# Moving the low-part split of the feed-forward output weights from the Vector engine to GpSimd, with a second semaphore for it

A Trainium2 kernel in raw Bass, reviewed for correctness before it was run.

## The reference

~~~python
import jax
import jax.numpy as jnp
from jax import lax
import numpy as np
D_MODEL = 1024
BATCH = 1
SEQ = 128
DEPTH = 4
DEC_BATCH = 1
DEC_SEQ = 256
PAST_LEN = 128
GRID_W = 64
N_MIXERS = 3
N_ATTN_LAYERS = (DEPTH + 2) // 3
N_CONV_LAYERS = (DEPTH + 1) // 3
N_HGRN_LAYERS = DEPTH // 3
N_MOD = 9
N_NORMS = 6
D_FF = 2816
FFN_RES = 0.5
ATTN_HEADS = 16
ATTN_KV_HEADS = 4
ATTN_GROUPS = ATTN_HEADS // ATTN_KV_HEADS
HEAD_DIM = 64
ATTN_DIM = ATTN_HEADS * HEAD_DIM
WINDOW = 128
BLOCK = 128
ATTN_SCALE = HEAD_DIM ** -0.5
ROPE_BASE = 10000.0
ROPE_PAIRS_PER_AXIS = HEAD_DIM // 4
CONV_WIDTH = 3
HGRN_HEADS = 8
HGRN_DK = 128
HGRN_DV = D_MODEL // HGRN_HEADS
HGRN_FD = HGRN_HEADS * HGRN_DK
CHUNK = 16
EPS = 1e-6
kernel_name = 'hybrid_diffusion_prefix_trunk_step'
def rmsnorm(x, g):
    xf = x.astype(jnp.float32)
    y = xf * lax.rsqrt(jnp.mean(xf * xf, axis=-1, keepdims=True) + EPS)
    return y.astype(x.dtype) * g
def modulate(x, shift, scale):
    return x * (1 + scale) + shift
def adaln(cond, w, b):
    m = jax.nn.silu(cond) @ w + b
    return [t[:, None, :] for t in jnp.split(m, N_MOD, axis=-1)]
def ffn_sublayer(x, shift, scale, gate, g_pre, g_post, w_in, w_out):
    h = modulate(rmsnorm(x, g_pre), shift, scale)
    a, b = jnp.split(h @ w_in, 2, axis=-1)
    h = (jax.nn.silu(a) * b) @ w_out
    return x + FFN_RES * gate * rmsnorm(h, g_post)
def axial_rope(L):
    rows = L // GRID_W
    row = jnp.repeat(jnp.arange(rows), GRID_W).astype(jnp.float32)
    col = jnp.tile(jnp.arange(GRID_W), rows).astype(jnp.float32)
    inv = ROPE_BASE ** (-jnp.arange(ROPE_PAIRS_PER_AXIS, dtype=jnp.float32) / ROPE_PAIRS_PER_AXIS)
    ang = jnp.concatenate([row[:, None] * inv, col[:, None] * inv], axis=-1)
    return jnp.cos(ang), jnp.sin(ang)
def apply_rope(x, cos, sin):
    x1, x2 = jnp.split(x, 2, axis=-1)
    c = cos[None, :, None, :]
    s = sin[None, :, None, :]
    return jnp.concatenate([x1 * c - x2 * s, x1 * s + x2 * c], axis=-1).astype(x.dtype)
def attn_project(h, w_qkv):
    B, L, _ = h.shape
    q, k, v = jnp.split(h @ w_qkv, [ATTN_DIM, ATTN_DIM + ATTN_KV_HEADS * HEAD_DIM], axis=-1)
    return (q.reshape(B, L, ATTN_HEADS, HEAD_DIM),
            k.reshape(B, L, ATTN_KV_HEADS, HEAD_DIM),
            v.reshape(B, L, ATTN_KV_HEADS, HEAD_DIM))
def sink_logits(sink, shape):
    s = sink.astype(jnp.float32).reshape(ATTN_KV_HEADS, ATTN_GROUPS)
    s = s.reshape((1,) * (len(shape) - 4) + (ATTN_KV_HEADS, ATTN_GROUPS, 1, 1))
    return jnp.broadcast_to(s, shape[:-1] + (1,))
def attn_context(h, w_qkv, w_o, sink):
    B, L, _ = h.shape
    q, k, v = attn_project(h, w_qkv)
    nqb = L // BLOCK
    qb = jnp.moveaxis(q.reshape(B, nqb, BLOCK, ATTN_KV_HEADS, ATTN_GROUPS, HEAD_DIM), 1, 0)
    def block(qi):
        s = jnp.einsum('bqkgd,bskd->bkgqs', qi, k).astype(jnp.float32) * ATTN_SCALE
        p = jax.nn.softmax(jnp.concatenate([s, sink_logits(sink, s.shape)], axis=-1), axis=-1)
        return jnp.einsum('bkgqs,bskd->bqkgd', p[..., :-1].astype(v.dtype), v)
    o = jnp.moveaxis(lax.map(block, qb), 0, 1).reshape(B, L, ATTN_DIM)
    return o @ w_o, k, v
def attn_latent(h, w_qkv, w_o, sink, k_ctx, v_ctx):
    B, L, _ = h.shape
    q, k, v = attn_project(h, w_qkv)
    cos, sin = axial_rope(L)
    q = apply_rope(q, cos, sin)
    k = apply_rope(k, cos, sin)
    nb = L // BLOCK
    qb = q.reshape(B, nb, BLOCK, ATTN_KV_HEADS, ATTN_GROUPS, HEAD_DIM)
    def band(t):
        tp = jnp.pad(t, ((0, 0), (BLOCK, BLOCK), (0, 0), (0, 0))).reshape(B, nb + 2, BLOCK, ATTN_KV_HEADS, HEAD_DIM)
        return jnp.concatenate([tp[:, :-2], tp[:, 1:-1], tp[:, 2:]], axis=2)
    kb, vb = band(k), band(v)
    n_band = 3 * BLOCK
    qi = jnp.arange(BLOCK)[:, None]
    u = jnp.arange(n_band)[None, :]
    in_window = jnp.abs(qi + BLOCK - u) <= WINDOW
    kpos = (jnp.arange(nb)[:, None] - 1) * BLOCK + jnp.arange(n_band)[None, :]
    in_range = (kpos >= 0) & (kpos < L)
    mask = in_window[None] & in_range[:, None, :]
    s_lat = jnp.einsum('bnqkgd,bnskd->bnkgqs', qb, kb).astype(jnp.float32) * ATTN_SCALE
    s_lat = jnp.where(mask[None, :, None, None], s_lat, -jnp.inf)
    s_ctx = jnp.einsum('bnqkgd,bskd->bnkgqs', qb, k_ctx).astype(jnp.float32) * ATTN_SCALE
    logits = jnp.concatenate([s_lat, s_ctx, sink_logits(sink, s_lat.shape)], axis=-1)
    p = jax.nn.softmax(logits, axis=-1).astype(v.dtype)
    o = (jnp.einsum('bnkgqs,bnskd->bnqkgd', p[..., :n_band], vb)
         + jnp.einsum('bnkgqs,bskd->bnqkgd', p[..., n_band:-1], v_ctx))
    return o.reshape(B, L, ATTN_DIM) @ w_o
def short_conv(h, w_in, cw, cb, w_out):
    L = h.shape[1]
    bg, cg, u = jnp.split(h @ w_in, 3, axis=-1)
    z = cg * u
    pad = CONV_WIDTH // 2
    zp = jnp.pad(z, ((0, 0), (pad, pad), (0, 0)))
    conv = cb + sum(zp[:, j:j + L] * cw[j] for j in range(CONV_WIDTH))
    return (bg * conv) @ w_out
def chunk_gla(q, k, v, logf, s0):
    B, L, H, _ = q.shape
    DV = v.shape[-1]
    n = L // CHUNK
    q, k, v, logf = (t.astype(jnp.float32).reshape(B, n, CHUNK, H, t.shape[-1]) for t in (q, k, v, logf))
    b = jnp.cumsum(logf, axis=2)
    tri = jnp.tril(jnp.ones((CHUNK, CHUNK), bool))
    diff = b[:, :, :, None] - b[:, :, None, :]
    decay = jnp.exp(jnp.where(tri[None, None, :, :, None, None], diff, -jnp.inf))
    scores = jnp.einsum('bnthd,bnshd,bntshd->bnhts', q, k, decay)
    o_intra = jnp.einsum('bnhts,bnshv->bnthv', scores, v)
    b_last = b[:, :, -1]
    kv = jnp.einsum('bnshd,bnshv->bnhdv', k * jnp.exp(b_last[:, :, None] - b), v)
    def step(S, xs):
        dec, kv_n = xs
        return dec[..., None] * S + kv_n, S
    S_fin, S_prev = lax.scan(step, s0.astype(jnp.float32),
                             (jnp.moveaxis(jnp.exp(b_last), 1, 0), jnp.moveaxis(kv, 1, 0)))
    S_prev = jnp.moveaxis(S_prev, 0, 1)
    o_inter = jnp.einsum('bnthd,bnhdv->bnthv', q * jnp.exp(b), S_prev)
    return (o_intra + o_inter).reshape(B, L, H, DV), S_fin
def hgrn_lower_bound(lb_param, li):
    p = jax.nn.softmax(lb_param.astype(jnp.float32), axis=0)
    return jnp.cumsum(p, axis=0)[li] - p[0]
def hgrn_mixer(h, w_in, lb_f, lb_b, norm_g, w_out, s0_f, s0_b):
    B, L, _ = h.shape
    zq, zi, zf, zb, zg = jnp.split(
        h @ w_in, [HGRN_FD, HGRN_FD + D_MODEL, 2 * HGRN_FD + D_MODEL, 3 * HGRN_FD + D_MODEL], axis=-1)
    heads = lambda t: t.reshape(B, L, HGRN_HEADS, -1)
    q = heads(jax.nn.silu(zq)) * HGRN_DK ** -0.5
    v = heads(zi)
    def gates(z, lb):
        lb = lb.reshape(HGRN_HEADS, HGRN_DK)
        f = lb + (1 - lb) * jax.nn.sigmoid(heads(z).astype(jnp.float32))
        return 1 - f, jnp.log(f)
    k_f, lf_f = gates(zf, lb_f)
    k_b, lf_b = gates(zb, lb_b)
    rev = lambda t: jnp.flip(t, axis=1)
    o_f, S_f = chunk_gla(q, k_f, v, lf_f, s0_f)
    o_b, S_b = chunk_gla(rev(q), rev(k_b), rev(v), rev(lf_b), s0_b)
    o = o_f + rev(o_b)
    o = rmsnorm(o, norm_g) * jax.nn.silu(heads(zg))
    return o.reshape(B, L, D_MODEL).astype(h.dtype) @ w_out, S_f.astype(h.dtype), S_b.astype(h.dtype)
def setup_inputs(seed: int = 0) -> dict:
    key = jax.random.key(seed)
    ks = jax.random.split(key, 24)
    nrm = lambda k, shape, s: jax.random.normal(k, shape, jnp.float32) * s
    D = D_MODEL
    qkv_dim = ATTN_DIM + 2 * ATTN_KV_HEADS * HEAD_DIM
    return {
        'x_prompt': nrm(ks[0], (BATCH, SEQ, D), 1.0),
        'x_sample': nrm(ks[1], (DEC_BATCH, DEC_SEQ, D), 1.0),
        'cache_k': nrm(ks[2], (DEC_BATCH, N_ATTN_LAYERS, PAST_LEN, ATTN_KV_HEADS, HEAD_DIM), 1.0),
        'cache_v': nrm(ks[3], (DEC_BATCH, N_ATTN_LAYERS, PAST_LEN, ATTN_KV_HEADS, HEAD_DIM), 1.0),
        'state_hgrn': nrm(ks[4], (DEC_BATCH, N_HGRN_LAYERS, 2, HGRN_HEADS, HGRN_DK, HGRN_DV), 0.5),
        'c': nrm(ks[5], (DEC_BATCH, D), 1.0),
        'c_ctx': nrm(ks[6], (D,), 1.0),
        'w_ada': nrm(ks[7], (DEPTH, D, N_MOD * D), 0.5 * D ** -0.5),
        'b_ada': nrm(ks[8], (DEPTH, N_MOD * D), 0.01),
        'norm_g': 1.0 + nrm(ks[9], (DEPTH, N_NORMS, D), 0.05),
        'w_ffn_in': nrm(ks[10], (DEPTH, 2, D, 2 * D_FF), D ** -0.5),
        'w_ffn_out': nrm(ks[11], (DEPTH, 2, D_FF, D), D_FF ** -0.5),
        'w_attn_qkv': nrm(ks[12], (N_ATTN_LAYERS, D, qkv_dim), D ** -0.5),
        'w_attn_o': nrm(ks[13], (N_ATTN_LAYERS, ATTN_DIM, D), ATTN_DIM ** -0.5),
        'attn_sink': nrm(ks[14], (N_ATTN_LAYERS, ATTN_HEADS), 1.0),
        'w_conv_in': nrm(ks[15], (N_CONV_LAYERS, D, 3 * D), D ** -0.5),
        'conv_w': nrm(ks[16], (N_CONV_LAYERS, CONV_WIDTH, D), CONV_WIDTH ** -0.5),
        'conv_b': nrm(ks[17], (N_CONV_LAYERS, D), 0.01),
        'w_conv_out': nrm(ks[18], (N_CONV_LAYERS, D, D), D ** -0.5),
        'w_hgrn_in': nrm(ks[19], (N_HGRN_LAYERS, D, 3 * HGRN_FD + 2 * D), D ** -0.5),
        'hgrn_lb': nrm(ks[20], (2, DEPTH, HGRN_FD), 1.0),
        'hgrn_norm_g': 1.0 + nrm(ks[21], (N_HGRN_LAYERS, HGRN_DV), 0.05),
        'w_hgrn_out': nrm(ks[22], (N_HGRN_LAYERS, D, D), D ** -0.5),
    }
def reference(x_prompt, x_sample, cache_k, cache_v, state_hgrn, c, c_ctx, w_ada, b_ada, norm_g,
              w_ffn_in, w_ffn_out, w_attn_qkv, w_attn_o, attn_sink, w_conv_in, conv_w, conv_b,
              w_conv_out, w_hgrn_in, hgrn_lb, hgrn_norm_g, w_hgrn_out):
    yp, ys = x_prompt, x_sample
    Bp = x_prompt.shape[0]
    Bs = x_sample.shape[0]
    new_k, new_v, new_s = [], [], []
    for li in range(DEPTH):
        kind, j = li % N_MIXERS, li // N_MIXERS
        mp = adaln(c_ctx[None, :], w_ada[li], b_ada[li])
        ms = adaln(c, w_ada[li], b_ada[li])
        g = norm_g[li]
        yp = ffn_sublayer(yp, mp[0], mp[1], mp[2], g[0], g[1], w_ffn_in[li, 0], w_ffn_out[li, 0])
        ys = ffn_sublayer(ys, ms[0], ms[1], ms[2], g[0], g[1], w_ffn_in[li, 0], w_ffn_out[li, 0])
        hp = modulate(rmsnorm(yp, g[2]), mp[3], mp[4])
        hs = modulate(rmsnorm(ys, g[2]), ms[3], ms[4])
        if kind == 0:
            op, kc, vc = attn_context(hp, w_attn_qkv[j], w_attn_o[j], attn_sink[j])
            os_ = attn_latent(hs, w_attn_qkv[j], w_attn_o[j], attn_sink[j], cache_k[:, j], cache_v[:, j])
            new_k.append(kc)
            new_v.append(vc)
        elif kind == 1:
            op = short_conv(hp, w_conv_in[j], conv_w[j], conv_b[j], w_conv_out[j])
            os_ = short_conv(hs, w_conv_in[j], conv_w[j], conv_b[j], w_conv_out[j])
        else:
            lb_f = hgrn_lower_bound(hgrn_lb[0], li)
            lb_b = hgrn_lower_bound(hgrn_lb[1], li)
            z0 = jnp.zeros((Bp, HGRN_HEADS, HGRN_DK, HGRN_DV), jnp.float32)
            op, sf, sb = hgrn_mixer(hp, w_hgrn_in[j], lb_f, lb_b, hgrn_norm_g[j], w_hgrn_out[j], z0, z0)
            os_, _, _ = hgrn_mixer(hs, w_hgrn_in[j], lb_f, lb_b, hgrn_norm_g[j], w_hgrn_out[j],
                                   state_hgrn[:, j, 0], state_hgrn[:, j, 1])
            new_s.append(jnp.stack([sf, sb], axis=1))
        yp = yp + mp[5] * rmsnorm(op, g[3])
        ys = ys + ms[5] * rmsnorm(os_, g[3])
        yp = ffn_sublayer(yp, mp[6], mp[7], mp[8], g[4], g[5], w_ffn_in[li, 1], w_ffn_out[li, 1])
        ys = ffn_sublayer(ys, ms[6], ms[7], ms[8], g[4], g[5], w_ffn_in[li, 1], w_ffn_out[li, 1])
    new_cache_k = jnp.stack(new_k, axis=1)
    new_cache_v = jnp.stack(new_v, axis=1)
    new_state_hgrn = jnp.stack(new_s, axis=1)
    return (yp, ys, new_cache_k, new_cache_v, new_state_hgrn)
_drawn_inputs = setup_inputs
def setup_inputs(seed=0):
    import zlib
    import numpy as np
    out = dict(_drawn_inputs(seed))
    spreads = {}
    factors = {'state_hgrn': 8.0, 'attn_sink': 8.0, 'conv_b': 22.205, 'hgrn_norm_g': 17.066}
    for name, (base, spread) in spreads.items():
        noise = np.random.default_rng([zlib.crc32(name.encode()), seed]).standard_normal(out[name].shape)
        drawn = base * np.exp(spread * noise) if base else spread * noise
        out[name] = jnp.asarray(drawn.astype(out[name].dtype))
    for name, factor in factors.items():
        out[name] = (out[name] * factor).astype(out[name].dtype)
    return out
~~~

## The kernel before

This version passed the check below.

Parts that the change does not touch are left out, as marked.

~~~python
from contextlib import ExitStack
import numpy as np
import concourse.bass as bass
from concourse import mybir
F32 = mybir.dt.float32
F32R = mybir.dt.float32r
I32 = mybir.dt.int32
ALU = mybir.AluOpType
ACT = mybir.ActivationFunctionType
AX_X = mybir.AxisListType.X
P = 128
D = 1024
DC = D // P
TP, TS = 128, 256
T = TP + TS
NT = T // P
DEPTH = 4
D_FF = 2816
FC = D_FF // P
N_MOD, N_NORMS = 9, 6
HEADS, KVH, HD = 16, 4, 64
EPS = 1e-6
GROUPS = ((0, TP), (TP, T))
GRID_W = 64
WINDOW = 128
HG = 8
HT = 11
SLOT = HT * P
ADA_COLS = 2 * P
LEVELS = 7
CREDIT = 4
RAW, RING, H2 = 4, 6, 4
TAIL = 4
DRAIN = 3
HGRN_KINDS = ("q", "ff", "fb", "v", "g")
HGRN_COLUMNS = ("q", "v", "ff", "fb", "g")
SLOTS = 2 * len(HGRN_KINDS)
CORE_AT = 6
# ... lines 39 to 80 left out
def build(nc, ins, outs, n_sub=12):
    W = ins
    sub_kind = ["ffn", "attn", "ffn", "ffn", "conv", "ffn", "ffn", "hgrn", "ffn", "ffn", "attn", "ffn"][:n_sub]
    N_SUB = len(sub_kind)
# ... lines 85 to 90 left out
    def at_b(f):
        return at_a(f) + 1
    def at_o(f):
        return 3 * f + 4 if f < FC - TAIL else 3 * FC - TAIL + f - (FC - TAIL)
    def ffn_blocks(s):
# ... lines 96 to 103 left out
    QKV_CHUNKS = [DC, DC + 1, 0, DC + 2, DC + 3] + list(range(1, DC))
# ... lines 105 to 128 left out
    for s in range(N_SUB):
# ... lines 130 to 139 left out
        use_end.append(list(uses))
        phases.append(mine)
        blocks += srcs
    first_block.append(len(blocks))
    def n_blocks(s):
        return first_block[s + 1] - first_block[s]
    def ffn_number(s):
        return sub_kind[:s].count("ffn")
    units_of = {0: (2, 8), 1: (8, 8), 2: (8, 13), 3: (13, 17), 4: (17, 17), 5: (17, 22), 6: (22, 26), 7: (26, 26),
                8: (26, 31), 9: (31, 36), 10: (36, 36), 11: (36, 36)}
    units_end = [units_of[s][1] for s in range(12)]
    FOLD_F = 4
    SIX = (4, 3, 3, 3, 4, 3)
    def unit_steps(s):
        u0, u1 = units_of[s]
        steps = SIX if u1 - u0 == len(SIX) else (FOLD_F,) * (u1 - u0)
        return [(u0 + i, sum(steps[:i]), n) for i, n in enumerate(steps)]
    def sums_of(s):
# ... lines 158 to 166 left out
    slab_number, fold_number, sum_number = {}, {}, {}
    for s in range(N_SUB):
        for u in range(*units_of[s]):
            for k in range(DC):
                slab_number[u, k] = len(slab_number)
                fold_number[u, k] = 2 * len(slab_number)
            sum_number[u] = len(sum_number) + 1
    def ada_src(u, k):
        return W["w_ada"][u // N_MOD, k * P:(k + 1) * P, (u % N_MOD) * D:(u % N_MOD + 1) * D]
# ... lines 176 to 203 left out
    h_end = at[0]
    raw = place("raw", [P, RAW, D], F32)
    w_hi = place("w_hi", [P, RING, D], F32R)
    w_lo = place("w_lo", [P, RING, D], F32R)
    x_at = at[0]
    at[0] += 67584
# ... lines 210 to 235 left out
    misc = place("misc", [P, 113], F32)
    CW, CB, CC, CX, LB, NG = 0, 24, 32, 40, 48, 112
    cond = place("cond", [P, DC, 32], F32)
    s_cols = place("s_cols", [P, DC, 2], F32)
    g_out = place("g_out", [P, 2, DC], F32)
    small = place("small", [P, 32], F32)
    o_ss, o_var_t, o_r = small[:, 0:6], small[:, 6:9], small[:, 9:12]
    y_ss, y_var_t, y_r = small[:, 12:18], small[:, 18:21], small[:, 21:24]
    m_half = small[:, 24:27]
    free_at = at[0]
    g_dram = nc.dram_tensor("g_dram", [N_SUB, 2, DC, P], F32, kind="Internal").ap()
    psum_stack = ExitStack()
    psum = [psum_stack.enter_context(nc.psum_tensor(f"bank{n}", [P, 512], F32)) for n in range(8)]
    sem_stack = ExitStack()
    def sem(name):
        return sem_stack.enter_context(nc.semaphore(name))
    raw_landed = [sem(f"raw_landed{n}") for n in range(RAW)]
    w_hi_made, w_lo_made, block_done = sem("w_hi_made"), sem("w_lo_made"), sem("block_done")
    bank_free = [sem(f"bank_free{n}") for n in range(4)]
    a_read, b_read, h2_hi_made, h2_lo_made = sem("a_read"), sem("b_read"), sem("h2_hi_made"), sem("h2_lo_made")
    ada_landed = [sem(f"ada_landed{n}") for n in range(DC // 2)]
    ada_first_in = [sem(f"ada_first_in{n}") for n in range(2 * DC)]
    fold_made, sums_made = sem("fold_made"), sem("sums_made")
    ada_used, rows_copied, rows_made = sem("ada_used"), sem("rows_copied"), sem("rows_made")
    ada_turned, mods_made = sem("ada_turned"), sem("mods_made")
    s_ready, g_ready, cols_step = sem("s_ready"), sem("g_ready"), sem("cols_step")
    g_written, g_landed = sem("g_written"), sem("g_landed")
    acc_done, squares_made, og_made, o_var_made, o_r_made = (
        sem("acc_done"), sem("squares_made"), sem("og_made"), sem("o_var_made"), sem("o_r_made"))
    h_lo_last, y_made, y_var_made, y_r_made, hn_made, hn_turned = (
        sem("h_lo_last"), sem("y_made"), sem("y_var_made"), sem("y_r_made"), sem("hn_made"), sem("hn_turned"))
    hf_low, hf_high = sem("hf_low"), sem("hf_high")
    h_low_made, h_high_made, h_lo_made = sem("h_low_made"), sem("h_high_made"), sem("h_lo_made")
    consts_in, consts_set = sem("consts_in"), sem("consts_set")
    vec_in, x_in = sem("vec_in"), sem("x_in")
    turn_done, turn_copied_v, turn_copied_a = sem("turn_done"), sem("turn_copied_v"), sem("turn_copied_a")
    cond_made = sem("cond_made")
    out_stored = sem("out_stored")
    def stores_until(s):
        return 2 * sub_kind[:s].count("attn")
    def need(eng, signal, n):
        if n > 0:
            eng.wait_ge(signal, n)
    def loop(n, body):
        for i in range(n):
            body(i)
    put = pool_of((ring_at, ring_end), (x_at, span[0]), span_rest, (h_at, h_end))
    ada_first = [put(f"ada_first{n}", [P, D]) for n in range(2 * DC)]
    vin = put("vin", [P, 6, P])
    VEC_ROWS = (128, 128, 32, 128, 64, 113)
    mix_hi_made, o_lo_made = sem("mix_hi_made"), sem("o_lo_made")
    def mixer_number(s):
        return s // 3
    SEG = (T, P, T)
    SEG_AT = (0, T, T + P)
    KEYS = sum(SEG)
    KT_ALL = KEYS // P
    SCALE = HD ** -0.5
# ... lines 294 to 321 left out
    ROPE = KVH + DC
# ... lines 323 to 335 left out
    LOW = 5
    PAIRS = HG // 2
    DIRS = 2
# ... lines 339 to 353 left out
    DECAYS = [2 * T - (2 * T >> lv) - T for lv in range(1, LEVELS + 2)]
# ... lines 355 to 357 left out
    SCORE, BYTOKEN, OUT = 2, 4, 6
# ... lines 359 to 364 left out
    def level_cols(lv):
        return slice(NT * 32 * (1 + lv % 2), NT * 32 * (2 + lv % 2))
    def evacuated(eng, s, p):
        bank = hgrn_bank(p)
        eng.wait_ge(bank_free[bank], phases[s][0].use0[bank] + hgrn_uses(p) + 2)
    def sigmoids(p):
        b = p % SLOTS
# ... lines 372 to 376 left out
    Q_STEPS, K_STEPS, T_STEPS, SCORE_STEPS = 2 + 2 * LEVELS + 2, 2 * LEVELS, LEVELS + 1, LEVELS + 1
# ... lines 378 to 411 left out
    ROPE_ORDER = [("k", 0), ("k", 1), ("q", 0), ("k", 2), ("k", 3)] + [("q", j) for j in range(1, DC)]
    FIRST_ROPES = 5
    Q_AT = {j: ROPE_ORDER.index(("q", j)) for j in range(DC)}
# ... lines 415 to 559 left out
    def act_attn(act, s, split):
        A = nc.scalar.activation
# ... lines 562 to 636 left out
    def dve_attn(dve, s, split):
        V = nc.vector
# ... lines 639 to 702 left out
    def gp_attn(gp, s):
        G = nc.gpsimd
# ... lines 705 to 711 left out
        def low_part(c):
            gp.wait_ge(mix_hi_made, DC * mi + c + 1)
            G.tensor_tensor(o_lo[:, c, :], tmp[:, 2 + c % 2, :], o_hi[:, c, :].bitcast(F32),
                            ALU.subtract).then_inc(o_lo_made, 1)
        gp.wait_ge(attn_in, 16 * 5 * (a + 1))
        G.tensor_scalar(sink8[:, :], sink[:, :], 1.0 / SCALE, None, ALU.mult).then_inc(sink8_made, 1)
# ... lines 718 to 724 left out
    def act_mix(act, ph, i, half):
        A = nc.scalar.activation
# ... lines 727 to 732 left out
    def dve_mix(dve, ph, i, half):
        V = nc.vector
# ... lines 735 to 762 left out
    def gp_mix(gp, ph, i):
        G = nc.gpsimd
        if ph.kind == "conv_g":
            for j in range(4):
                c = 4 * i + j
                gp.wait_ge(mix_hi_made, DC * mixer_number(ph.s) + c + 1)
                G.tensor_tensor(o_lo[:, c, :], tmp[:, j, :], o_hi[:, c, :].bitcast(F32),
                                ALU.subtract).then_inc(o_lo_made, 1)
    def gp_core(gp, s):
        if sub_kind[s] == "hgrn":
# ... lines 773 to 945 left out
    def act_lower_bound(act):
        A = nc.scalar.activation
        act.wait_ge(lb_step, 2)
        A(lb_exp[:, :, :, :], lb_exp[:, :, :, :], ACT.Exp).then_inc(lb_step, 1)
    def act_hgrn(act, s, split):
        A = nc.scalar.activation
# ... lines 952 to 1034 left out
    def dve_lower_bound(dve):
        V = nc.vector
# ... lines 1037 to 1039 left out
        MAX, SUM, TOP, LOWER, REST = range(5)
        V.tensor_reduce(cols(MAX), row.rearrange("p d l c -> p d c l"), AX_X, ALU.max).then_inc(lb_step, 1)
        dve.wait_ge(lb_step, 1)
        V.tensor_tensor(lb_exp[:, :, :, :], row, cols(MAX).unsqueeze(2).to_broadcast([P, DIRS, DEPTH, HG]),
                        ALU.subtract).then_inc(lb_step, 1)
        dve.wait_ge(lb_step, 3)
        V.tensor_reduce(cols(SUM), lb_exp[:, :, :, :].rearrange("p d l c -> p d c l"), AX_X,
# ... lines 1047 to 1054 left out
    def dve_hgrn(dve, s, split):
        V = nc.vector
# ... lines 1057 to 1124 left out
        def step(i, k):
            if k == LEVELS + 2 and i >= 0:
                for z in range(2):
                    gate(z, i)
            for z in range(2):
                if k == 1 and i > 0:
                    norm_diagonal(z, i - 1)
                elif k == LEVELS:
                    far(z, i)
                elif k == LEVELS + 2 and i + 1 < PAIRS:
                    queries(z, i + 1)
            for z in range(2):
                if k < LEVELS:
                    level(z, i, k)
            for z in range(2):
                if k < LOW:
                    merge(z, i, k)
                if k == 0 and i > 0:
                    norm_variance(z, i - 1)
                elif k == 2 and i > 0:
                    norm_output(z, i - 1)
        for p in range(in_blocks[s]):
# ... lines 1147 to 1162 left out
    def gp_hgrn_core(gp, s):
        G = nc.gpsimd
        mi = mixer_number(s)
        gp.wait_ge(mods_made, units_end[s])
        def level(z, i, lv):
            h = 2 * i + z
            if lv == 0:
                need(gp, q_step[z], Q_STEPS * i)
            gp.wait_ge(scr_done[z], SCORE_STEPS * i + 2 + lv)
            need(gp, k_step[z], K_STEPS * i + 2 * lv)
            if lv == 0:
                for d in range(DIRS):
# ... lines 1175 to 1188 left out
        def low_part(z, i):
            h = 2 * i + z
            gp.wait_ge(mix_hi_made, DC * mi + h + 1)
            G.tensor_tensor(o_lo[:, h, :], tmp[:, 2 + z, :], o_hi[:, h, :].bitcast(F32),
                            ALU.subtract).then_inc(o_lo_made, 1)
        for i in range(PAIRS):
            for lv in range(LEVELS):
                for z in range(2):
                    level(z, i, lv)
                for z in range(2):
                    if lv == 0 and i > 0:
                        norm_root(z, i - 1)
                    elif lv == 3 and i > 0:
                        low_part(z, i - 1)
        for make in (norm_root, low_part):
            for z in range(2):
                make(z, PAIRS - 1)
    block_ctx = nc.Block()
    blk = block_ctx.__enter__()
    def group_of(t):
        return 0 if t == 0 else 1
    def tokens(t):
        return slice(t * P, (t + 1) * P)
    def square_number(e, t, n, of_y):
        if e == 0:
            return 2 * t + n
        first = 2 * NT + 4 * NT * (e - 1)
        return first + (2 * t + n if e == N_SUB else 4 * t + 2 * of_y + n)
    def columns(n):
        return slice(n * D // 2, (n + 1) * D // 2)
    def acc_number(s, t, n):
        return (2 * NT - 1) * s + 2 * t + n + 1
    @blk.sync
    def _(sp):
        def load_block(b):
            need(sp, w_lo_made, b - RAW + 1)
            src = blocks[b]
            dst = raw[:, b % RAW, :]
            if len(src.shape) == 3:
                dst = dst.rearrange("p (k n) -> p k n", n=P)
            sp.dma_start(dst, src).then_inc(raw_landed[b % RAW], 16)
        def load_ada(u, k):
            n = slab_number[u, k]
            if n < DC // 2:
                sp.wait_ge(ada_used, 1)
            else:
                sp.wait_ge(fold_made, 2 * (n - DC // 2 + 1))
            sp.dma_start(ada_raw[:, n % (DC // 2), :], ada_src(u, k)).then_inc(ada_landed[n % (DC // 2)], 16)
        def write_gains(s):
            sp.wait_ge(g_ready, s + 1)
            sp.dma_start(g_dram[s].rearrange("g c p -> p (g c)"), g_out[:, :, :].rearrange("p g c -> p (g c)"),
                         allow_slow_non_contiguous=True).then_inc(g_written, 16)
        def read_gains(s):
            sp.wait_ge(g_written, 16 * (s + 1))
            need(sp, og_made, 2 * NT * s)
            src = g_dram[s:s + 1].rearrange("s g c p -> s (g c p)").to_broadcast([P, 2 * D])
            sp.dma_start(g_rows[:, :, :].rearrange("p g d -> p (g d)"), src).then_inc(g_landed, 16)
        def sub_layer(s):
            b0 = first_block[s]
            slabs = {}
            if sub_kind[s] == "ffn":
                for f in range(FC):
                    for n, slab in enumerate(slabs_at(s, f)):
                        slabs.setdefault(at_a(f) + 3 + n, []).append(slab)
            for b in range(n_blocks(s)):
                if s > 0 or b >= 4:
                    load_block(b0 + b)
                for u, k in slabs.get(b, ()):
                    if s > 0 and sub_kind[s - 1] == "attn":
                        sp.wait_ge(pv_done, DC * (attn_number(s - 1) + 1))
                    load_ada(u, k)
                if sub_kind[s] == "ffn":
                    if b == n_blocks(s) - 3:
                        write_gains(s)
                elif b == (3 if sub_kind[s] == "attn" else 12):
                    sp_core_start(sp, s)
                elif sub_kind[s] == "hgrn" and b % SLOTS == 4 and b > 2 * SLOTS:
                    i = b // SLOTS - 2
                    sp_hgrn_state_out(sp, i)
                    sp_hgrn_state_in(sp, i + 1)
            if sub_kind[s] != "ffn":
                write_gains(s)
            if sub_kind[s] == "attn":
# ... lines 1272 to 1288 left out
                sp.dma_start(y[:, 0, :], W["x_prompt"][0]).then_inc(x_in, 16)
                sp.dma_start(y[:, 1:3, :], W["x_sample"][0].rearrange("(t p) d -> p t d", p=P)).then_inc(x_in, 16)
        for b in range(4):
            load_block(b)
        for s in range(N_SUB):
            sub_layer(s)
        def store(dst, t):
            for n in range(2):
                sp.wait_ge(y_made, 2 * NT * (N_SUB - 1) + 2 * t + n + 1)
                sp.dma_start(dst[:, columns(n)], y[:, t, columns(n)]).then_inc(out_stored, 16)
        store(outs["y_prompt"][0], 0)
        for t in (1, 2):
            store(outs["y_sample"][0, (t - 1) * P:t * P, :], t)
        sp.wait_ge(out_stored, 16 * (2 * NT + stores_until(N_SUB)))
    @blk.tensor
    def _(pe):
        mm = nc.tensor.matmul
        def in_block(b, bank):
            pe.wait_ge(w_lo_made, b + 1)
            out = psum[bank][:, 0:T]
            for k in range(DC):
                wh = w_hi[:, b % RING, k * P:(k + 1) * P]
                wl = w_lo[:, b % RING, k * P:(k + 1) * P]
                mm(out, wh, h_hi[:, k, :], start=(k == 0), stop=False)
                mm(out, wh, h_lo[:, k, :], start=False, stop=False)
                last = mm(out, wl, h_hi[:, k, :], start=False, stop=(k == DC - 1))
            last.then_inc(block_done, 1)
        def first_blocks(s, banks):
            b0, n = first_block[s], 2 * NT * (s + 1)
            for pair in range(DC // 2):
                pe.wait_ge(h_low_made if pair < 2 else h_high_made, n - 1 + pair % 2)
                rest = slice(P, T)
                for j, bank in enumerate(banks):
                    if pair == 0:
                        pe.wait_ge(w_lo_made, b0 + j + 1)
                    for k in (2 * pair, 2 * pair + 1):
                        for w in (w_hi, w_lo):
                            mm(psum[bank][:, rest], w[:, (b0 + j) % RING, k * P:(k + 1) * P], h_hi[:, k, rest],
                               start=False, stop=False, skip_group_check=True)
            for half in (1, 0):
                pe.wait_ge(h_lo_made, (NT - 1) * (2 * (s + 1) - half))
                pe.wait_ge(h_lo_last, 2 * (s + 1) - half)
                for j, bank in enumerate(banks):
                    for k in range(4 * half, 4 * half + 4):
                        last = mm(psum[bank][:, 0:T], w_hi[:, (b0 + j) % RING, k * P:(k + 1) * P], h_lo[:, k, :],
                                  start=False, stop=(k == 3), skip_group_check=True)
                    if half == 0:
                        last.then_inc(block_done, 1)
        def first_tile(s):
            b0 = first_block[s]
            for k in range(DC):
                pe.wait_ge(h_low_made if k < 4 else h_high_made, 2 * NT * s + 2)
                for j, bank in enumerate(first_banks(s)):
                    pe.wait_ge(w_lo_made, b0 + j + 1)
                    for w in (w_hi, w_lo):
                        mm(psum[bank][:, 0:P], w[:, (b0 + j) % RING, k * P:(k + 1) * P], h_hi[:, k, 0:P],
                           start=(k == 0 and w is w_hi), stop=False, skip_group_check=True)
        def first_banks(s):
            return (6, 7) if sub_kind[s] == "ffn" else (0, 1)
        def out_half(b, t, n, hi, lo, opens, closes):
            out = psum[2 * t + n][:, :]
            mm(out, hi[:, tokens(t)], w_hi[:, b % RING, columns(n)], start=opens, stop=False)
            mm(out, hi[:, tokens(t)], w_lo[:, b % RING, columns(n)], start=False, stop=False)
            return mm(out, lo[:, tokens(t)], w_hi[:, b % RING, columns(n)], start=False, stop=closes)
        def moving_out(s, c):
            if sub_kind[s] == "ffn":
                return h2_hi[:, c % H2, :], h2_lo[:, c % H2, :]
            return o_hi[:, c, :], o_lo[:, c, :]
        def out_ready(s, c):
            if sub_kind[s] == "ffn":
                pe.wait_ge(h2_lo_made, FC * ffn_number(s) + c + 1)
            else:
                pe.wait_ge(o_lo_made, DC * mixer_number(s) + c + 1 + CREDIT)
        def out_block(s, c, b, tiles=range(NT)):
            pe.wait_ge(w_lo_made, b + 1)
            out_ready(s, c)
            hi, lo = moving_out(s, c)
            for t in tiles:
                for n in range(2):
                    last = out_half(b, t, n, hi, lo, c == 0, False)
            if t == NT - 1:
                last.then_inc(block_done, 1)
        def turn_normed(e, t):
            for half in range(2):
                pe.wait_ge(hn_made, 2 * (NT * e + t) + half + 1)
                for k in range(4 * half, 4 * half + 4):
                    last = nc.tensor.transpose(psum[2 * t + half][:, k % 4 * P:(k % 4 + 1) * P],
                                               hn[:, t % 2, k * P:(k + 1) * P], ident)
                last.then_inc(hn_turned, 1)
        def out_tail(s, chunks, b):
            e = s + 1
            order = [(n, i) for n in range(2) for i in range(TAIL)]
            late_last = [(n, i) for n in range(2) for i in range(TAIL - 1)] + [(0, TAIL - 1), (1, TAIL - 1)]
            for t in range(NT):
                for n, i in late_last if t == 0 else order:
                    if t == 0 and n == 0:
                        pe.wait_ge(w_lo_made, b + i + 1)
                        out_ready(s, chunks[i])
                    hi, lo = moving_out(s, chunks[i])
                    last = out_half(b + i, t, n, hi, lo, False, i == TAIL - 1)
                    if t == NT - 1 and n == 1:
                        last.then_inc(block_done, 1)
                    elif i == TAIL - 1:
                        last.then_inc(acc_done, 1)
                    if t == NT - 1 and n == 0 and i == 0 and e < N_SUB:
                        turn_normed(e, 0)
            if e < N_SUB:
                turn_normed(e, 1)
                if sub_kind[s] == "ffn":
                    pe.wait_ge(a_read, FC * (ffn_number(s) + 1))
                    pe.wait_ge(b_read, FC * (ffn_number(s) + 1))
                    need(pe, mods_made, units_end[s])
                pe.wait_ge(hf_low, NT * e + 1)
                pe.wait_ge(hf_high, NT * e + 1)
                first_tile(e)
# ... lines 1404 to 1412 left out
        def fold_columns(u, bank):
            pe.wait_ge(sums_made, sum_number[u])
            need(pe, mods_made, u)
            parts = fold_sums[:, :, :].rearrange("p g (c r) -> p r c g", r=4)
            for r in range(4):
# ... lines 1418 to 1426 left out
        def slab_landed(half):
# ... lines 1428 to 1431 left out
            return slab
        def ffn(s):
            b0, n0 = first_block[s], FC * ffn_number(s)
            folds = folds_of(s)
            for f in range(FC):
                if f == 0:
                    first_blocks(s, (6, 7))
# ... lines 1439 to 1443 left out
                if f in folds:
                    pe.wait_ge(a_read, n0 + f + 1)
                    fold_columns(folds[f], 6)
                if 1 <= f <= FC - TAIL:
                    out_block(s, f - 1, b0 + at_o(f - 1))
                if f in folds and f < FC - 1:
                    pe.wait_ge(mods_made, folds[f] + 1)
            out_tail(s, range(FC - TAIL, FC), b0 + at_o(FC - TAIL))
        def mixer(s):
            b0, n_in = first_block[s], in_blocks[s]
            def out_part(c, tiles):
                out_block(s, c, b0 + n_in + c, tiles=tiles)
# ... lines 1456 to 1510 left out
    def _(act):
        A = nc.scalar.activation
        def split(b):
            if b >= len(blocks):
                return
            act.wait_ge(raw_landed[b % RAW], 16 * (b // RAW + 1))
            need(act, block_done, b - RING + 1)
            A(w_hi[:, b % RING, :], raw[:, b % RAW, :], ACT.Copy).then_inc(w_hi_made, 1)
        def ada_copy(half, bank):
            u = half // 2
            act.wait_ge(ada_used, 2 * u + 1)
            need(act, ada_turned, u)
            A(ada_rows[:, :], psum[bank][:, 0:ADA_COLS], ACT.Copy).then_inc(rows_copied, 1)
        def ffn(s):
            b0, n0 = first_block[s], FC * ffn_number(s)
            split_to = 6
# ... lines 1527 to 1537 left out
        def mixer(s):
            b0, n_in = first_block[s], in_blocks[s]
            if sub_kind[s] == "attn":
                load_table(ACT.Exp)
# ... lines 1542 to 1555 left out
        def out_squares(e, t, n):
            s = e - 1
            if t < NT - 1 or n == 0:
                act.wait_ge(acc_done, acc_number(s, t, n))
            else:
                act.wait_ge(block_done, first_block[e])
            number = square_number(e, t, n, False)
            act.wait_ge(squares_made, number - 2)
            A(junk[number % 3], psum[2 * t + n][:, :], ACT.Square, scale=1.0 / 32,
              accum_out=o_ss[:, 2 * t + n:2 * t + n + 1]).then_inc(squares_made, 1)
        def y_squares(e, t):
            for n in range(2):
# ... lines 1568 to 1571 left out
                number = square_number(e, t, n, True)
                need(act, squares_made, number - 2)
                A(junk[number % 3], y[:, t, columns(n)], ACT.Square, scale=1.0 / 32,
                  accum_out=y_ss[:, 2 * t + n:2 * t + n + 1]).then_inc(squares_made, 1)
        def modulate(e, t, half):
            act.wait_ge(hn_turned, 2 * (NT * e + t) + half + 1)
            act.wait_ge(s_ready, e + 1)
            if t == NT - 1 and half == 0:
                act.wait_ge(h_low_made, 2 * NT * (e + 1))
            g = group_of(t)
# ... lines 1582 to 1587 left out
        def boundary(e):
            if e > 0 and sub_kind[e - 1] in ("attn", "hgrn"):
                load_table(ACT.Silu)
            if e == N_SUB:
                for t in range(NT):
                    out_squares(e, t, 0)
# ... lines 1594 to 1610 left out
            else:
# ... lines 1612 to 1621 left out
                modulate(e, 2, 0)
            if e < N_SUB:
                for b in range(2, 6):
                    split(first_block[e] + b)
        def turn_copy(n, dst, src):
            act.wait_ge(turn_done, n + 1)
# ... lines 1628 to 1632 left out
            act.dma_start(vin[0:nr, n, :], src[r0:r0 + nr, :]).then_inc(vec_in, 16)
        for n, dst in ((1, b_cols[:, 128:256]), (3, g_cols[:, 0:128]), (5, misc[:, :])):
            turn_copy(n, dst, psum[n % 4][:, 0:VEC_ROWS[n]])
        act.wait_ge(turn_copied_a, 3)
        act.wait_ge(cond_made, 1)
        A(cond[:, :, 0], misc[:, CX:CX + DC], ACT.Silu).then_inc(cond_made, 1)
        A(cond[:, :, 1], misc[:, CC:CC + DC], ACT.Silu).then_inc(cond_made, 1)
        for s in range(N_SUB):
            boundary(s)
            if sub_kind[s] == "ffn":
                ffn(s)
            else:
                mixer(s)
        boundary(N_SUB)
    @blk.vector
    def _(dve):
        V = nc.vector
        def split(b):
            if b >= len(blocks):
                return
            dve.wait_ge(w_hi_made, b + 1)
            V.tensor_tensor(w_lo[:, b % RING, :], raw[:, b % RAW, :], w_hi[:, b % RING, :].bitcast(F32),
                            ALU.subtract).then_inc(w_lo_made, 1)
        def ada_add(half, bank):
            u = half // 2
            dve.wait_ge(ada_used, 2 * u + 2)
            dve.wait_ge(rows_copied, u + 1)
            V.tensor_tensor(ada_rows[:, :], psum[bank][:, 0:ADA_COLS], ada_rows[:, :], ALU.add).then_inc(rows_made, 1)
        def fold_slab(u, k):
            n = slab_number[u, k]
            dve.wait_ge(ada_landed[n % (DC // 2)], 16 * (n // (DC // 2) + 1))
            if k == 0:
                need(dve, sums_made, sum_number[u] - 1)
            for g in range(2):
                slab, c, acc = ada_raw[:, n % (DC // 2), :], cond[:, k, g:g + 1], fold[:, g, :]
                if k == 0:
                    V.tensor_scalar(acc, slab, c, None, ALU.mult).then_inc(fold_made, 1)
# ... lines 1670 to 1673 left out
        def fold_sum(u):
            dve.wait_ge(fold_made, fold_number[u, DC - 1])
            need(dve, ada_turned, u)
            V.tensor_reduce(fold_sums[:, :, :], fold[:, :, :].rearrange("p g (b i) -> p g b i", i=32), AX_X, ALU.add,
                            apply_transpose=True).then_inc(sums_made, 1)
        def mod_add(u, bank, at=0):
            dve.wait_ge(ada_turned, u + 1)
            bias = b_cols[:, mod_cols(u)].unsqueeze(2).to_broadcast([P, DC, 2])
            V.tensor_tensor(mod[:, mod_cols(u), :], psum[bank][:, at:at + 2 * DC].rearrange("p (c g) -> p c g", g=2),
                            bias, ALU.add).then_inc(mods_made, 1)
        def ffn(s):
            b0, n0 = first_block[s], FC * ffn_number(s)
            sums, folds = sums_of(s), folds_of(s)
            split_to = 6
            for f in range(FC):
                if f > 0:
                    for b in range(split_to, at_a(f) + 7):
# ... lines 1691 to 1693 left out
                dve.wait_ge(block_done, b0 + at_b(f) + 1)
                need(dve, h2_lo_made, n0 + f - 1)
                V.tensor_tensor(tmp[:, 2 + f % 2, :], psum[7][:, 0:T], tmp[:, f % 2, :], ALU.mult).then_inc(b_read, 1)
                dve.wait_ge(b_read, n0 + f + 1)
                if f >= H2:
                    dve.wait_ge(block_done, b0 + at_o(f - H2) + 1)
                V.tensor_copy(h2_hi[:, f % H2, :], tmp[:, 2 + f % 2, :]).then_inc(h2_hi_made, 1)
                if f in folds:
# ... lines 1702 to 1704 left out
                for u, k in slabs_at(s, f):
                    fold_slab(u, k)
            for b in range(split_to, n_blocks(s) + 2):
                split(b0 + b)
        def mixer(s):
            b0, n_in = first_block[s], in_blocks[s]
            for ph in phases[s]:
                if ph.kind == "hgrn":
# ... lines 1713 to 1747 left out
        def normed(e, t):
            dve.wait_ge(y_r_made, NT * e + t + 1)
            need(dve, y_made, 2 * (NT * (e - 1) + t) + 2 if e > 0 else 0)
            need(dve, hn_turned, 2 * (NT * e + t) - 2)
            for n in range(2):
                V.tensor_scalar(hn[:, t % 2, columns(n)], y[:, t, columns(n)], y_r[:, t:t + 1], None,
# ... lines 1754 to 1769 left out
        def lo_last(e, half):
# ... lines 1771 to 1773 left out
            V.tensor_tensor(h_lo[:, ks, tokens(t)], hf[:, t, ks, :], h_hi[:, ks, tokens(t)].bitcast(F32),
                            ALU.subtract).then_inc(h_lo_last, 1)
        def boundary(e):
            if e == 0:
# ... lines 1778 to 1820 left out
            else:
                for t in range(NT):
# ... lines 1823 to 1825 left out
                    residual(e, t)
            if e < N_SUB:
                for b in range(2, 6):
                    split(first_block[e] + b)
        def turn_copy(n, dst, src):
            dve.wait_ge(turn_done, n + 1)
# ... lines 1832 to 1840 left out
        dve.wait_ge(turn_copied_a, 1)
        for s in range(N_SUB):
            boundary(s)
            if sub_kind[s] == "ffn":
                ffn(s)
            else:
                mixer(s)
        boundary(N_SUB)
    @blk.gpsimd
    def _(gp):
        G = nc.gpsimd
        cols_n = [0]
        def scale_gains(s):
            gp.wait_ge(mods_made, 3 * s + 2)
            for signal, n in ((h_low_made, 2 * NT * s), (h_high_made, 2 * NT * s), (hf_low, NT * s), (hf_high, NT * s)):
                need(gp, signal, n)
            g = g_cols[:, norm_col(s, 0):norm_col(s, 0) + DC].unsqueeze(2).to_broadcast([P, DC, 2])
            n = cols_n[0] = cols_n[0] + 1
# ... lines 1859 to 1861 left out
        def out_gains(s):
            gp.wait_ge(mods_made, 3 * s + 3)
            need(gp, g_written, 16 * s)
            g = g_cols[:, norm_col(s, 1):norm_col(s, 1) + DC].unsqueeze(1).to_broadcast([P, 2, DC])
            m = mod[:, mod_cols(3 * s + 2), :].rearrange("p c g -> p g c")
# ... lines 1867 to 1873 left out
        def gains(s):
            out_gains(s)
            if s + 1 < N_SUB:
                scale_gains(s + 1)
        def out_root(e, t):
# ... lines 1879 to 1883 left out
        def lo_half(e, t, half):
            gp.wait_ge(h_high_made if half else h_low_made, 2 * (NT * e + t) + 2)
            ks = slice(4 * half, 4 * half + 4)
            G.tensor_tensor(h_lo[:, ks, tokens(t)], hf[:, t, ks, :], h_hi[:, ks, tokens(t)].bitcast(F32),
                            ALU.subtract).then_inc(h_lo_made, 1)
        def boundary(e):
            if e == 0:
                for t in range(NT):
                    y_root(e, t)
                scale_gains(0)
                for half in (1, 0):
                    for t in range(NT - 1):
                        lo_half(e, t, half)
            elif e < N_SUB:
                for t in range(NT):
                    out_root(e, t)
                    y_root(e, t)
                gp.wait_ge(h_high_made, 2 * (NT * e + NT - 2) + 2)
                for half in (1, 0):
                    for t in range(NT - 1):
                        lo_half(e, t, half)
            else:
                for t in range(NT):
                    out_root(e, t)
        def ffn(s):
            n0 = FC * ffn_number(s)
            for f in range(FC):
                if f == FC - TAIL:
                    gains(s)
                gp.wait_ge(h2_hi_made, n0 + f + 1)
                G.tensor_tensor(h2_lo[:, f % H2, :], tmp[:, 2 + f % 2, :], h2_hi[:, f % H2, :].bitcast(F32),
                                ALU.subtract).then_inc(h2_lo_made, 1)
        def mixer(s):
            for ph in phases[s]:
                if ph.kind == "conv_g":
                    gains(s)
                for i in range(ph.groups):
                    gp_mix(gp, ph, i)
            if sub_kind[s] == "hgrn":
                gains(s)
            elif sub_kind[s] == "attn":
                out_gains(s)
            gp_core(gp, s)
            if sub_kind[s] == "attn":
                scale_gains(s + 1)
        gp.sem_inc(o_lo_made, CREDIT)
        gp.wait_ge(turn_copied_a, 2)
        gp.wait_ge(turn_copied_v, 3)
        gp.wait_ge(consts_set, 2)
        for s in range(N_SUB):
            boundary(s)
            if sub_kind[s] == "ffn":
                ffn(s)
            else:
                mixer(s)
        boundary(N_SUB)
    block_ctx.__exit__(None, None, None)
    sem_stack.close()
    psum_stack.close()
INPUTS = ["x_prompt", "x_sample", "cache_k", "cache_v", "state_hgrn", "c", "c_ctx", "w_ada", "b_ada", "norm_g",
          "w_ffn_in", "w_ffn_out", "w_attn_qkv", "w_attn_o", "attn_sink", "w_conv_in", "conv_w", "conv_b",
          "w_conv_out", "w_hgrn_in", "hgrn_lb", "hgrn_norm_g", "w_hgrn_out"]
OUTPUTS = [("y_prompt", (1, TP, D)), ("y_sample", (1, TS, D)), ("new_k", (1, 2, TP, KVH, HD)),
           ("new_v", (1, 2, TP, KVH, HD)), ("new_state", (1, 1, 2, HG, P, P))]
def kernel(**inputs):
# ... lines 1949 to 1953 left out
    ins = {name: nc.dram_tensor(name, a.shape, mybir.dt.from_np(a.dtype), kind="ExternalInput").ap()
           for name, a in arrays.items()}
    outs = {name: nc.dram_tensor(name, shape, F32, kind="ExternalOutput").ap() for name, shape in OUTPUTS}
# ... lines 1957 to 1960 left out
~~~

## The change

The Vector engine makes the low half (`raw - w_hi`) of every weight block. In the feed-forward sub-layers the change hands the output-projection blocks to GpSimd, which lightens the Vector engine's load. GpSimd signals them on `w_lo_made_gp`. `low_made` selects the semaphore and the count for a block, and all waits for low parts go through it. GpSimd makes two blocks at the start of a sub-layer and then works two output blocks ahead, in the same loop that makes `h2_lo`.

~~~diff
--- before.py
+++ after.py
@@ -250,8 +250,9 @@
     def sem(name):
         return sem_stack.enter_context(nc.semaphore(name))
     raw_landed = [sem(f"raw_landed{n}") for n in range(RAW)]
     w_hi_made, w_lo_made, block_done = sem("w_hi_made"), sem("w_lo_made"), sem("block_done")
+    w_lo_made_gp = sem("w_lo_made_gp")
     bank_free = [sem(f"bank_free{n}") for n in range(4)]
     a_read, b_read, h2_hi_made, h2_lo_made = sem("a_read"), sem("b_read"), sem("h2_hi_made"), sem("h2_lo_made")
     ada_landed = [sem(f"ada_landed{n}") for n in range(DC // 2)]
     ada_first_in = [sem(f"ada_first_in{n}") for n in range(2 * DC)]
@@ -270,8 +271,19 @@
     vec_in, x_in = sem("vec_in"), sem("x_in")
     turn_done, turn_copied_v, turn_copied_a = sem("turn_done"), sem("turn_copied_v"), sem("turn_copied_a")
     cond_made = sem("cond_made")
     out_stored = sem("out_stored")
+    def by_gpsimd(s, b):
+        return sub_kind[s] == "ffn" and any(b == at_o(c) for c in range(FC))
+    low_count, low_of_gp, counts = [], [], [0, 0]
+    for s in range(N_SUB):
+        for b in range(n_blocks(s)):
+            low_of_gp.append(by_gpsimd(s, b))
+            counts[low_of_gp[-1]] += 1
+            low_count.append(counts[low_of_gp[-1]])
+    def low_made(eng, b):
+        if b >= 0:
+            eng.wait_ge(w_lo_made_gp if low_of_gp[b] else w_lo_made, low_count[b])
     def stores_until(s):
         return 2 * sub_kind[:s].count("attn")
     def need(eng, signal, n):
         if n > 0:
@@ -1220,9 +1232,9 @@
         return (2 * NT - 1) * s + 2 * t + n + 1
     @blk.sync
     def _(sp):
         def load_block(b):
-            need(sp, w_lo_made, b - RAW + 1)
+            low_made(sp, b - RAW)
             src = blocks[b]
             dst = raw[:, b % RAW, :]
             if len(src.shape) == 3:
                 dst = dst.rearrange("p (k n) -> p k n", n=P)
@@ -1303,9 +1315,9 @@
     @blk.tensor
     def _(pe):
         mm = nc.tensor.matmul
         def in_block(b, bank):
-            pe.wait_ge(w_lo_made, b + 1)
+            low_made(pe, b)
             out = psum[bank][:, 0:T]
             for k in range(DC):
                 wh = w_hi[:, b % RING, k * P:(k + 1) * P]
                 wl = w_lo[:, b % RING, k * P:(k + 1) * P]
@@ -1319,9 +1331,9 @@
                 pe.wait_ge(h_low_made if pair < 2 else h_high_made, n - 1 + pair % 2)
                 rest = slice(P, T)
                 for j, bank in enumerate(banks):
                     if pair == 0:
-                        pe.wait_ge(w_lo_made, b0 + j + 1)
+                        low_made(pe, b0 + j)
                     for k in (2 * pair, 2 * pair + 1):
                         for w in (w_hi, w_lo):
                             mm(psum[bank][:, rest], w[:, (b0 + j) % RING, k * P:(k + 1) * P], h_hi[:, k, rest],
                                start=False, stop=False, skip_group_check=True)
@@ -1338,9 +1350,9 @@
             b0 = first_block[s]
             for k in range(DC):
                 pe.wait_ge(h_low_made if k < 4 else h_high_made, 2 * NT * s + 2)
                 for j, bank in enumerate(first_banks(s)):
-                    pe.wait_ge(w_lo_made, b0 + j + 1)
+                    low_made(pe, b0 + j)
                     for w in (w_hi, w_lo):
                         mm(psum[bank][:, 0:P], w[:, (b0 + j) % RING, k * P:(k + 1) * P], h_hi[:, k, 0:P],
                            start=(k == 0 and w is w_hi), stop=False, skip_group_check=True)
         def first_banks(s):
@@ -1359,9 +1371,9 @@
                 pe.wait_ge(h2_lo_made, FC * ffn_number(s) + c + 1)
             else:
                 pe.wait_ge(o_lo_made, DC * mixer_number(s) + c + 1 + CREDIT)
         def out_block(s, c, b, tiles=range(NT)):
-            pe.wait_ge(w_lo_made, b + 1)
+            low_made(pe, b)
             out_ready(s, c)
             hi, lo = moving_out(s, c)
             for t in tiles:
                 for n in range(2):
@@ -1381,9 +1393,9 @@
             late_last = [(n, i) for n in range(2) for i in range(TAIL - 1)] + [(0, TAIL - 1), (1, TAIL - 1)]
             for t in range(NT):
                 for n, i in late_last if t == 0 else order:
                     if t == 0 and n == 0:
-                        pe.wait_ge(w_lo_made, b + i + 1)
+                        low_made(pe, b + i)
                         out_ready(s, chunks[i])
                     hi, lo = moving_out(s, chunks[i])
                     last = out_half(b + i, t, n, hi, lo, False, i == TAIL - 1)
                     if t == NT - 1 and n == 1:
@@ -1647,9 +1659,9 @@
     @blk.vector
     def _(dve):
         V = nc.vector
         def split(b):
-            if b >= len(blocks):
+            if b >= len(blocks) or low_of_gp[b]:
                 return
             dve.wait_ge(w_hi_made, b + 1)
             V.tensor_tensor(w_lo[:, b % RING, :], raw[:, b % RAW, :], w_hi[:, b % RING, :].bitcast(F32),
                             ALU.subtract).then_inc(w_lo_made, 1)
@@ -1904,16 +1916,25 @@
                         lo_half(e, t, half)
             else:
                 for t in range(NT):
                     out_root(e, t)
+        def weight_low(s, c):
+            b = first_block[s] + at_o(c)
+            gp.wait_ge(w_hi_made, b + 1)
+            G.tensor_tensor(w_lo[:, b % RING, :], raw[:, b % RAW, :], w_hi[:, b % RING, :].bitcast(F32),
+                            ALU.subtract).then_inc(w_lo_made_gp, 1)
         def ffn(s):
             n0 = FC * ffn_number(s)
+            for c in range(2):
+                weight_low(s, c)
             for f in range(FC):
                 if f == FC - TAIL:
                     gains(s)
                 gp.wait_ge(h2_hi_made, n0 + f + 1)
                 G.tensor_tensor(h2_lo[:, f % H2, :], tmp[:, 2 + f % 2, :], h2_hi[:, f % H2, :].bitcast(F32),
                                 ALU.subtract).then_inc(h2_lo_made, 1)
+                if f + 2 < FC:
+                    weight_low(s, f + 2)
         def mixer(s):
             for ph in phases[s]:
                 if ph.kind == "conv_g":
                     gains(s)
~~~

## The check

The check is the build for the chip, then a run in the instruction-level simulator with its race detector on. The run must end, and the outputs must be finite and agree with the reference within bounds. The ways it can end:

A. it passes
B. a data race: two accesses to the same memory (SBUF, PSUM or DRAM) that nothing orders, a PSUM bank conflict among them
C. a semaphore race: a wait that different increments can meet, or an increment or clear that is not ordered with a wait and can change what the wait sees
D. deadlock or hang: instructions wait on each other for ever, whether the build finds the cycle, the simulator stops, or the run times out
E. NaN or inf turns up in an output or on the way
F. wrong values: finite, but they differ from the reference by more than the check allows
G. a read of memory that was never written or still holds another tile's data, or an access out of bounds
H. the build refuses the kernel: no space, an operand or instruction that the hardware rules do not allow, or a check of the builder such as low-precision accumulation
I. the chip stops the program with an error

## The review, before the run

**Counts on the two semaphores.** `low_count` numbers each block within its own class, in global block order. The Vector engine skips `low_of_gp[b]` blocks. GpSimd makes c = 0 and 1, then `f + 2` for f = 0..19, so it makes 22 blocks per sub-layer in rising `at_o(c)`. Increments match the counts, and each semaphore has one incrementing engine. Safe.

**`raw` reuse.** `low_made(sp, b - RAW)` waits for the maker of exactly the block whose slot is overwritten. That maker waited on `w_hi_made`, so the Scalar engine's read of the slot is covered too. Safe.

**`w_hi` / `w_lo` reuse.** The new `weight_low` waits only on `w_hi_made`. The Scalar engine's split has already waited on `block_done >= b - RING + 1`, which orders the tensor engine's reads of the old slot before the GpSimd write. Changing writer between slot uses is ordered by the same chain. Safe.

**Operands.** GpSimd reads and writes SBUF only, with the fp32 subtract and bitcast that the Vector engine used. Numerics are unchanged.

**Sub-layer start.** Block 4 (`at_o(0)`) is now made after GpSimd's `boundary`. Nothing in that boundary needs a load at or beyond block 8, because the Vector engine's own splits of blocks 2 to 5 also came after its boundary. Safe.

**In-order waits on GpSimd.** This is the place of least trust. `weight_low(s, f + 2)` now sits between `h2_lo(f)` and `h2_lo(f + 1)`, so its wait must never depend on `h2_lo(f + 1)`.

In the steady part, `at_o(f + 2) = 3f + 10`. The Scalar engine's split of that block needs `block_done >= b0 + 3f + 5`, meaning blocks through 3f + 4. Block 3f + 4 is output block f, which needs only `h2_lo(f)`. The load of raw block 3f + 10 needs the low part of 3f + 6, a Vector block. There is no cycle here; for f = 15, block 55 needs blocks through 49, which is output block 15.

The tail breaks this spacing. FC = 22 and TAIL = 4, so `at_o(17) = 55` but `at_o(18) = 3*22 - 4 = 62`, not 58. Blocks 56 to 61 are the last six input blocks.

At f = 16 GpSimd makes `h2_lo(16)` and then calls `weight_low(s, 18)`:

- GpSimd waits for `w_hi_made >= b0 + 63`.
- The Scalar engine's `split(b0 + 62)` waits for `block_done >= b0 + 57`, so blocks 0 to 56 must be complete.
- Block 55 is output block 17. At its trip 18 the tensor engine runs `out_block(s, 17, ...)`, where `out_ready` waits for `h2_lo_made >= FC * ffn_number(s) + 18`.
- The 18th `h2_lo` is GpSimd's trip f = 17, which comes after the `weight_low` it is blocked in.

So GpSimd waits on the Scalar engine, which waits on the tensor engine, which waits on GpSimd. `block_done` rises strictly in block order, and no other increment can fill the gap. A ring of six blocks cannot reach block 62 while block 55 is unfinished. Timing does not matter: the first feed-forward sub-layer, s = 0, always stops here.

The old code had no such cycle. GpSimd's loop waited only for `h2_hi_made` and `gains`, and the Vector engine split blocks in its own later trips.

**`gains(s)` at f = 18.** Its `mods_made` values come from folds finished by about f = 14. It would be safe, but it is never reached.

**Data races before the stop.** Every new access has a semaphore chain, so none is expected to be reported first.

Chances: A 3%, B 2%, C 1%, D 92%, E 0.5%, F 0.5%, G 0.5%, H 0.5%, I 0%.

Forecast: D.

## The result

The version deadlocked.

~~~text
DeadlockException: Deadlock detected!
simulate(): machine quiescent with 47 timeline(s) still parked — deadlock:
  core 0 I-22330: parked on SemWait { wait: SyncWait { sync_type: semaphore, id: 106, ant_name: Some("block_done"), wait_mode: sem_ge_imm, wait_value: Some(56), wait_reg: None }, receive_overhead_ns: 8 }
  core 0 I-22332: parked on DeviceAcquire { device: Engine { engine: Activation, component: WAIT_STAGE }, role: OTHER, parts: DeviceParts { mask: 65535, mode: 0 } }
  core 0 I-26707: parked on SemWait { wait: SyncWait { sync_type: semaphore, id: 104, ant_name: Some("w_hi_made"), wait_mode: sem_ge_imm, wait_value: Some(62), wait_reg: None }, receive_overhead_ns: 7 }
  core 0 I-26710: parked on DeviceAcquire { device: Engine { engine: DVE, component: WAIT_STAGE }, role: OTHER, parts: DeviceParts { mask: 65535, mode: 0 } }
  core 0 I-32325: parked on SemWait { wait: SyncWait { sync_type: semaphore, id: 104, ant_name: Some("w_hi_made"), wait_mode: sem_ge_imm, wait_value: Some(63), wait_reg: None }, receive_overhead_ns: 35 }
  core 0 I-32327: parked on DeviceAcquire { device: Engine { engine: Pool, component: WAIT_STAGE }, role: OTHER, parts: DeviceParts { mask: 65535, mode: 0 } }
  core 0 I-32329: parked on DeviceAcquire { device: Engine { engine: Pool, component: WAIT_STAGE }, role: OTHER, parts: DeviceParts { mask: 65535, mode: 0 } }
  core 0 I-32331: parked on DeviceAcquire { device: Engine { engine: Pool, component: WAIT_STAGE }, role: OTHER, parts: DeviceParts { mask: 65535, mode: 0 } }
  core 0 I-32333: parked on DeviceAcquire { device: Engine { engine: Pool, component: WAIT_STAGE }, role: OTHER, parts: DeviceParts { mask: 65535, mode: 0 } }
  core 0 I-32337: parked on DeviceAcquire { device: Engine { engine: Pool, component: WAIT_STAGE }, role: OTHER, parts: DeviceParts { mask: 65535, mode: 0 } }
  core 0 I-3786: parked on DeviceAcquire { device: Engine { engine: PE, component: WAIT_STAGE }, role: OTHER, parts: DeviceParts { mask: 65535, mode: 0 } }
  core 0 I-3786: parked on SemWait { wait: SyncWait { sync_type: semaphore, id: 115, ant_name: Some("h2_lo_made"), wait_mode: sem_ge_imm, wait_value: Some(18), wait_reg: None }, receive_overhead_ns: 29 }
  core 0 I-3787: parked on DeviceAcquire { device: Engine { engine: PE, component: WAIT_STAGE }, role: OTHER, parts: DeviceParts { mask: 65535, mode: 0 } }
  core 0 I-3788: parked on DeviceAcquire { device: Engine { engine: PE, component: WAIT_STAGE }, role: OTHER, parts: DeviceParts { mask: 65535, mode: 0 } }
[cut]
~~~

## The repair

A later version passed the same check. Against the failing version:

~~~diff
--- before.py
+++ after.py
@@ -1918,28 +1918,27 @@
                 for t in range(NT):
                     out_root(e, t)
         def weight_low(s, c):
             b = first_block[s] + at_o(c)
             gp.wait_ge(w_hi_made, b + 1)
             G.tensor_tensor(w_lo[:, b % RING, :], raw[:, b % RAW, :], w_hi[:, b % RING, :].bitcast(F32),
                             ALU.subtract).then_inc(w_lo_made_gp, 1)
         def ffn(s):
             n0 = FC * ffn_number(s)
-            for c in range(2):
-                weight_low(s, c)
+            weight_low(s, 0)
             for f in range(FC):
                 if f == FC - TAIL:
                     gains(s)
                 gp.wait_ge(h2_hi_made, n0 + f + 1)
                 G.tensor_tensor(h2_lo[:, f % H2, :], tmp[:, 2 + f % 2, :], h2_hi[:, f % H2, :].bitcast(F32),
                                 ALU.subtract).then_inc(h2_lo_made, 1)
-                if f + 2 < FC:
-                    weight_low(s, f + 2)
+                for c in ([f + 1] if f + 1 < FC - TAIL else [2 * f - FC + 2, 2 * f - FC + 3] if FC - 4 < f < FC - 1 else []):
+                    weight_low(s, c)
         def mixer(s):
             for ph in phases[s]:
                 if ph.kind == "conv_g":
                     gains(s)
                 for i in range(ph.groups):
                     gp_mix(gp, ph, i)
             if sub_kind[s] == "hgrn":
                 gains(s)
             elif sub_kind[s] == "attn":
~~~

## Which parts matter

Each of these was run through the same check:

- only the part of the repair at lines 1927 to 1928 (from `for c in range(2):`) of the failing version: deadlocked, as before
- only the part of the repair at lines 1935 to 1936 (from `if f + 2 < FC:`) of the failing version: failed with a data race ("RaceCondition: Single-core race (core 0) / WRITE(w_lo_54) without proper synchronization with prior op WRITE(w_lo_54) which is Pool instruction #16, but this WRITE is only synchronized with Pool instructions through #14. / Prior Instruction I-32257 :  PL TensorTensor wait:S[w_hi_made]>=8 out=[dt.float32r@w_lo_54_set+1024:[[6144, 128], [1, 1024]]] in=[dt.float32@raw_52_set+3072:[[4096, 128], [1, 1024]], dt.float32@w_hi_53_set+1024:[[6144, 128], [1, 1024]]] op=AluOpType.subtract  update:S[w_lo_made_gp]++1")

## Why

**The lines at fault.** They are `if f + 2 < FC:` and `weight_low(s, f + 2)`, together with the step in `at_o`. In the steady part `at_o(f) = 3 * f + 4`, so the output block two ahead lies six blocks later, exactly `RING`. At the tail the formula changes: `at_o(17) = 55` but `at_o(18) = 3 * 22 - 4 = 62`. At f = 16 the step from block 52 to block 62 is ten.

**Code order on each engine.** The numbers are for s = 0, where `first_block[0]` and `n0` are 0. The printed values 56, 62, 63 and 18 fit that sub-layer.

- GpSimd, trip f = 16: it makes `h2_lo` for chunk 16, the 17th increment of `h2_lo_made`. It then calls `weight_low(s, 18)`, which waits for `w_hi_made` >= 63. The 18th increment belongs to trip 17, which comes after that call.
- Scalar engine: block b waits for `block_done` >= b - RING + 1. Block 61 needs 56 and comes before block 62, whose split makes the 63rd `w_hi_made`.
- Tensor engine, trip f = 18: `out_block(s, 17, ...)` uses block 55. `out_ready` waits for `h2_lo_made` >= 18. Only after that can block 55 raise `block_done` to 56.

**The cycle.** GpSimd waits for the Scalar engine's 63rd split. The Scalar engine is parked before its 62nd, waiting for the tensor engine's 56th block. The tensor engine waits for GpSimd's 18th `h2_lo`, which lies behind the call GpSimd is parked in.

The message shows all three, with the engine of each wait read off the neighbouring instruction ids: Activation on `block_done` 56, Pool on `w_hi_made` 63, and PE on `h2_lo_made` 18. The Vector engine's wait for `w_hi_made` 62 is a consequence. It wants block 61, which the Scalar engine cannot split, and it holds nothing that the other three wait for.

**What the repair does.** The new loop lines make c = f + 1 for f = 0 to 16, so trip 16 makes block 55 instead of block 62. Trips 17 and 18 make none. Trip 19 makes c = 18 and 19, and trip 20 makes c = 20 and 21.

When GpSimd reaches block 62, `h2_lo` of chunk 17 is two trips old, so block 55 can finish. Blocks 62 to 65 need blocks through 56 to 59. `h2_hi` of chunks 19 and 20 already waits for `at_b(f) + 1`. `at_a` is left out, but if the six remaining input blocks 56 to 61 come in pairs, those blocks are then done. The circular wait is gone, so this cures the fault and does not merely silence the check.

**The two halves.** The line `weight_low(s, 0)` before the loop does not break the cycle. Alone it still deadlocked. By the code, trip 16 still calls `weight_low(s, 18)`, and c = 1 is left unmade; the message of that run is not printed.

It is nevertheless needed with the new loop. With the old prologue, c = 1 is made both before the loop and at the end of trip 0. The race report fits that: `wait:S[w_hi_made]>=8` is block `at_o(1) = 7`, in slot 1 of `w_lo` and slot 3 of `raw`. That race comes from the mixture and is not a second fault of the failing version.

**Not settled.** The run with only the loop lines stopped early, so it does not itself show the deadlock gone; the full repair does. The original reached trip 16, so a lead of two works through trip 15 of the first sub-layer. Whether postponing only c = 18 until after trip 17's `h2_lo` would suffice is not run. Whether trips 17 to 19 of the old schedule hide another cycle is also not shown.

## On a chip

Yes: the three waits form a cycle by program order and count, so on a chip the kernel would hang too, whatever the timing. This rests on the code. The Trainium skill's "Debugging Trainium Hangs" page lists an unsatisfiable set of semaphore waits among the usual causes of kernel-level hangs.

## The review in hindsight

The forecast of D was right, and the cause was the one found. The deciding step was to put numbers into `at_o` on both sides of the tail, "`at_o(17) = 55` but `at_o(18) = 3*22 - 4 = 62`, not 58", and not to carry the steady-state argument to the end. It then placed the 18th `h2_lo` after the blocked `weight_low` in GpSimd's own order.

One detail could be sharper. The review names the wait of `split(b0 + 62)` for `block_done >= b0 + 57`, which is a true requirement but not the first one to block. The run shows it parked one split earlier, on 56, which is block 61. Checking the splits in order, 61 before 62, would have given that: 61 - 6 + 1 = 56. The missing block, 55, is the same and the cycle does not change.

The remark that the folds finish "by about f = 14" rested on lines that are left out. The run stopped before `gains(s)`.

## What to carry to other kernels

When work moves into another engine's in-order loop with a lead, each wait it adds must not depend on anything that loop signals later. Check the lead against the ring depth at every place where the block numbering changes: here a lead of two was exactly `RING` in the steady part and ten blocks at f = 16, where the tail begins. When the lead changes, change the prologue with it and count that each block is made once; the half repair made one block twice and the checker reported a race.
